# A change to a kernel

A Trainium2 kernel in Tile for eight cores. Each change is traced through the code before it is run; then its result is given, and at the end why.

## The inputs

From the reference program:

~~~python
D_MODEL = 2048
BATCH = 1
SEQ = 256
DEPTH = 2
DEC_BATCH = 1
DEC_SEQ = 512
PAST_LEN = 128
HEAD_DIM = 64
N_HEADS_TOTAL = D_MODEL // HEAD_DIM
H_C = N_HEADS_TOTAL // 4
H_A = (N_HEADS_TOTAL - H_C) // 2
H_B = N_HEADS_TOTAL - H_C - H_A
KV_A = H_A // 4
KV_B = H_B // 4
KV_C = H_C // 4
C_PATTERNS = ((128, 1), (512, 4), (2048, 16))
N_C_GROUPS = len(C_PATTERNS)
D_MIX = (H_A + H_B + H_C) * HEAD_DIM
BLOCK = 128
WIN_A = 128
GRID_W = 64
ROPE_THETA = 10000.0
T5_BUCKETS = 32
T5_MAX_DISTANCE = 1024
N_BIAS_HEADS = H_A + N_C_GROUPS * H_C
RMS_EPS = 1e-6
NEG_INF = -1e30
SPLIT_SIZES = (
    H_A * HEAD_DIM, KV_A * HEAD_DIM, KV_A * HEAD_DIM, H_A * HEAD_DIM,
    H_B * HEAD_DIM, KV_B * HEAD_DIM, KV_B * HEAD_DIM, H_B * HEAD_DIM,
    N_C_GROUPS * H_C * HEAD_DIM, N_C_GROUPS * KV_C * HEAD_DIM, N_C_GROUPS * KV_C * HEAD_DIM, H_C * HEAD_DIM,
)
D_IN_PROJ = sum(SPLIT_SIZES)
kernel_name = "hybrid_parallel_group_encoder"
_drawn_inputs = setup_float32
def setup_float32(seed: int = 0) -> dict:
    key = jax.random.key(0)
    ks = jax.random.split(key, 13)
    f32 = jnp.float32
    return {
        "x_prompt": jax.random.normal(ks[0], (BATCH, SEQ, D_MODEL), f32),
        "x_sample": jax.random.normal(ks[1], (DEC_BATCH, DEC_SEQ, D_MODEL), f32),
        "ln_g": 1.0 + 0.05 * jax.random.normal(ks[2], (DEPTH, D_MODEL), f32),
        "w_in": jax.random.normal(ks[3], (DEPTH, D_MODEL, D_IN_PROJ), f32) * D_MODEL ** -0.5,
        "q_norm_a": 1.0 + 0.05 * jax.random.normal(ks[4], (DEPTH, HEAD_DIM), f32),
        "k_norm_a": 1.0 + 0.05 * jax.random.normal(ks[5], (DEPTH, HEAD_DIM), f32),
        "sink_a": 0.5 * jax.random.normal(ks[6], (DEPTH, H_A), f32),
        "q_norm_b": 1.0 + 0.05 * jax.random.normal(ks[7], (DEPTH, HEAD_DIM), f32),
        "k_norm_b": 1.0 + 0.05 * jax.random.normal(ks[8], (DEPTH, HEAD_DIM), f32),
        "q_norm_c": 1.0 + 0.05 * jax.random.normal(ks[9], (DEPTH, HEAD_DIM), f32),
        "k_norm_c": 1.0 + 0.05 * jax.random.normal(ks[10], (DEPTH, HEAD_DIM), f32),
        "rel_bias": 0.1 * jax.random.normal(ks[11], (T5_BUCKETS, N_BIAS_HEADS), f32),
        "w_out": jax.random.normal(ks[12], (DEPTH, D_MIX, D_MODEL), f32) * D_MIX ** -0.5,
    }
def setup_float32(seed=0):
    import zlib
    import numpy as np
    out = dict(_drawn_inputs(seed))
    spreads = {}
    factors = {'ln_g': 6.004,
     'q_norm_a': 8.0,
     'k_norm_a': 8.0,
     'sink_a': 8.0,
     'q_norm_b': 8.0,
     'k_norm_b': 8.0,
     'q_norm_c': 8.0,
     'k_norm_c': 8.0,
     'rel_bias': 8.0}
    for name, (base, spread) in spreads.items():
        noise = np.random.default_rng([zlib.crc32(name.encode()), seed]).standard_normal(out[name].shape)
        drawn = base * np.exp(spread * noise) if base else spread * noise
        out[name] = jnp.asarray(drawn.astype(out[name].dtype))
    for name, factor in factors.items():
        out[name] = (out[name] * factor).astype(out[name].dtype)
    return out
def setup_inputs():
    return {k: jnp.asarray(v).astype(jnp.bfloat16) for k, v in setup_float32(0).items()}
~~~

## The kernel

This version passes the check below. Parts that the changes do not touch are left out, as marked.

~~~python
import contextlib
import math
import numpy as np
import ml_dtypes
import concourse.bass as bass
from concourse import mybir
dt = mybir.dt
ALU = mybir.AluOpType
ACTF = mybir.ActivationFunctionType
AX = mybir.AxisListType
F32, F32R, F16, BF = dt.float32, dt.float32r, dt.float16, dt.bfloat16
ALL = [list(range(8))]
EPS = 1e-6
NEG = -1e30
TOK = 768
NCH = 16
S_U2 = 1.0 / 64.0
# ... lines 18 to 22 left out
def _bucket(rel):
    half, me = 16, 8
# ... lines 25 to 89 left out
def kernel(tc, ins, outs):
# ... lines 91 to 95 left out
    rem = within(pid - hi * 4, 0, 3)
    jj = within(pid // 2 - hi * 2, 0, 1)
    cj = pid // 6
    half = within(pid - (pid // 2) * 2, 0, 1)
# ... lines 100 to 102 left out
    SB = tc.tile_pool(name="sb", bufs=1)
    UP = tc.tile_pool(name="up", bufs=1)
    ST = tc.tile_pool(name="st", bufs=1)
    WK = tc.tile_pool(name="wk", bufs=2)
    PB = tc.tile_pool(name="pb", bufs=5, space=bass.MemoryType.PSUM)
    PX = tc.tile_pool(name="px", bufs=3, space=bass.MemoryType.PSUM)
    DR = tc.tile_pool(name="dr", bufs=1, space=bass.MemoryType.DRAM)
    with SB as sb, UP as up, WK as wk, PB as pb, PX as px, DR as dr, contextlib.ExitStack() as es_:
# ... lines 111 to 114 left out
        id16 = sb.tile([128, 128], F16, name="id16", tag="id16")
# ... lines 116 to 134 left out
        with nc.allow_non_contiguous_dma(reason="small"):
# ... lines 136 to 158 left out
        for c in range(4):
            for k in range(4):
                kt = c * 4 + k
                ps = px.tile([128, TOK], BF, name="pst", tag="aux")
# ... lines 163 to 179 left out
        gln = sb.tile([2, 6, 256], BF, name="gln", tag="rb")
        nc.gpsimd.memset(gln[:], -NEG)
        pl = px.tile([4, 7 * NW], F32, name="pl", tag="aux")
        nc.tensor.matmul(pl[:], rbf[:, 0:4], oh[:], start=True, stop=True)
        nc.vector.tensor_copy(out=ln[:, :, 127 - WT:128 + WT], in_=pl[:].rearrange("p (d t) -> p d t", t=NW))
        pl2 = px.tile([2, 385], F32, name="pl2", tag="aux")
# ... lines 186 to 188 left out
        LD = dr.tile([4 * 1792 + 1536 + 512], BF, name="lines", tag="lines")
        w_in, w_out = ins["w_in"], ins["w_out"]
        def load_w(l, hook=None):
# ... lines 192 to 196 left out
            qo = ab_base + 192 * rem
            qc = [3840 + 512 * g + 64 * pid for g in range(3)]
            pieces = [
                [(0, ko[0], 64), (64, ko[1], 64)],
                [(0, ko[2], 64), (64, vo[2], 64)],
                [(0, vo[0], 64), (64, vo[1], 64)],
                [(0, qo, 64), (64, qc[0], 64)],
                [(0, qo + 64, 64), (64, qc[1], 64)],
                [(0, qo + 128, 64), (64, qc[2], 64)],
# ... lines 206 to 219 stand in the diff
            nc.sync.dma_start(out=wo[:, :, 0, :], in_=ab[0:128])
            nc.sync.dma_start(out=wo[0:64, :, 1, :], in_=ab[128:192])
# ... lines 222 to 228 stand in the diff
            def win(o, P, D, J):
                v = LD[o:o + D * 256].rearrange("(o d j) -> o d j", o=1, j=256)[:, :, 0:J]
                a = list(list(x) for x in v.ap)
                return bass.AP(v.tensor, v.offset, [[1, P]] + a[1:])
            tab = sb.tile([128, 28, 128], BF, name="tab", tag="tab")
            nc.sync.dma_start(out=tab[:], in_=win(0, 128, 28, 128))
            tp = sb.tile([128, 28, 64], BF, name="tabp", tag="tabp")
            tg = sb.tile([128, 4, 128], BF, name="tg", tag="tg")
            nc.sync.dma_start(out=tg[:], in_=win(7168 + 256, 128, 4, 128))
            tgp = sb.tile([128, 5, 64], BF, name="tgp", tag="tgp")
# ... lines 239 to 244 left out
        bones = sb.tile([128, 128], F32R, name="bones", tag="bones")
        nc.vector.tensor_copy(out=bones[:], in_=bo32[:])
        ones32 = sb.tile([128, 128], F32, name="ones32", tag="ones32")
        nc.vector.memset(ones32[:], 1.0)
        onesr = sb.tile([128, 128], F32R, name="onesr", tag="onesr")
        nc.vector.tensor_copy(out=onesr[:], in_=ones32[:])
        ones_s = sb.tile([128, 128], F32R, name="ones_s", tag="ones_s")
        nc.vector.tensor_scalar(out=ones_s[:], in0=ones32[:], scalar1=1.0 / (16 * 2048), scalar2=None, op0=ALU.mult)
        pn = px.tile([128, 14], BF, name="pn", tag="aux")
        nc.tensor.transpose(pn[:], nt[:], idb[0:14, 0:14])
        nvf = sb.tile([128, 14], F32, name="nvf", tag="nvf")
        nc.vector.tensor_copy(out=nvf[:], in_=pn[:])
# ... lines 257 to 264 stand in the diff
                    nc.vector.tensor_scalar(out=s3[:], in0=s2[:], scalar1=-1.0, scalar2=None, op0=ALU.mult)
                    sinks.append((s2, s3))
            gl2f = sb.tile([128, 2], F32, name="gl2f", tag="gl2f")
            nc.vector.tensor_scalar(out=gl2f[:], in0=nvf[:, 12:14], scalar1=S_U2, scalar2=None, op0=ALU.mult)
            return gl2f
        sinks = []
        SWAP = [(i + 16) % 32 for i in range(32)]
        qgain, kgain = [], []
        for l in range(2):
            nv = {n: nvf[:, 2 * i + l:2 * i + l + 1] for i, n in enumerate(("ka", "kb", "kc", "qa", "qb", "qc"))}
            ga = sb.tile([128, 2], F32, name=f"qg{l}", tag=f"qg{l}")
            t1 = wk.tile([128, 2], F32, name="t1", tag="tiny")
            nc.vector.tensor_scalar(out=t1[0:64, 0:1], in0=nv["qa"][0:64], scalar1=flags[0:64, 0:1], scalar2=-0.125, op0=ALU.mult, op1=ALU.mult)
            nc.vector.tensor_scalar(out=t1[0:64, 1:2], in0=nv["qb"][0:64], scalar1=flags[0:64, 1:2], scalar2=-0.125, op0=ALU.mult, op1=ALU.mult)
            nc.vector.tensor_tensor(out=ga[0:64, 0:1], in0=t1[0:64, 0:1], in1=t1[0:64, 1:2], op=ALU.add)
            nc.vector.tensor_scalar(out=ga[64:128, 0:1], in0=nv["qc"][64:128], scalar1=-0.125, scalar2=None, op0=ALU.mult)
            nc.vector.stream_shuffle(out=ga[:, 1:2], in_=ga[:, 0:1], mask=SWAP)
            qgain.append(ga)
            ka = sb.tile([128, 2], F32, name=f"kg{l}", tag=f"kg{l}")
            t3 = wk.tile([128, 3], F32, name="t3", tag="tiny3")
            for i, n in enumerate(("ka", "kb", "kc")):
                nc.vector.tensor_scalar(out=t3[:, i:i + 1], in0=nv[n], scalar1=flags[:, 3 + i:4 + i], scalar2=None, op0=ALU.mult)
            nc.vector.reduce_sum(out=ka[:, 0:1], in_=t3[:], axis=AX.X)
            nc.vector.stream_shuffle(out=ka[:, 1:2], in_=ka[:, 0:1], mask=SWAP)
            kgain.append(ka)
        kty = within(jj - cj, 0, 1)
        def rope_load(l):
            out = []
            for nm, N, gains in (("k", 384, kgain[l]), ("q", TOK, qgain[l])):
                for cs, g in (("cos", 0), ("sin", 1)):
                    P = 64 if nm == "q" else 128
# ... lines 296 to 301 left out
                    src = cst[cs][bass.ds(kty, 1), :, bass.ds(half * 384, 384)] if nm == "k" else cst[cs][bass.ds(hi, 1), 0:64, :]
                    nc.scalar.dma_start(out=b[:P, :N], in_=src.rearrange("o p t -> (o p) t"))
                    out.append((t, b, P, N, gains[:, g:g + 1]))
            return out
        def rope_scale(l, loaded, which):
            for t, b, P, N, g in loaded[2 * which:2 * which + 2]:
                nc.scalar.activation(out=t[:P, 0:N], in_=b[:P, :N], func=ACTF.Copy, scale=g[:P, :])
        rts0 = rope_load(0)
        def stats(pss, s):
            eb = sb.tile([1, TOK], F32R, name="epsb", tag="epsb")
            epb = sb.tile([128, 1], F32, name="epb", tag="epb")
            nc.vector.memset(epb[:], EPS * s * s)
            rb = sb.tile([128, TOK], F32, name="rb", tag="rb")
            for ps, a, b in pss:
                nc.vector.tensor_scalar(out=eb[:, a:b], in0=ps[0:1, :b - a], scalar1=EPS, scalar2=EPS * s * s, op0=ALU.add, op1=ALU.mult)
                nc.scalar.activation(out=rb[:, a:b], in_=ps[:, :b - a], func=ACTF.Ln, scale=s * s, bias=epb[:])
            nc.scalar.activation(out=rb[:], in_=rb[:], func=ACTF.Exp, scale=-0.5)
            return eb, rb
        def stats0():
            ms = sb.tile([128, 6], F32, name="ms", tag="ms")
            nc.vector.reduce_sum(out=ms[:], in_=ms4[:], axis=AX.X)
            dg = wk.tile([128, 6, 128], F32R, name="dg", tag="sqr")
            for b in range(6):
                nc.vector.tensor_scalar(out=dg[:, b, :], in0=id32[:], scalar1=ms[:, b:b + 1], scalar2=1.0 / 2048, op0=ALU.mult, op1=ALU.mult)
            pss = []
            for a, b in ((0, 256), (256, TOK)):
# ... lines 328 to 334 stand in the diff
        xres = sb.tile([128, 2, TOK], F32, name="xres", tag="xres")
        def load_res():
            xo = wk.tile([128, 6, 256], BF, name="xo", tag="rr")
            cs = bass.ds(pid * 256, 256)
            for b in range(2):
                nc.sync.dma_start(out=xo[b * 64:b * 64 + 64, 0:2, :], in_=XR[0][b][:, :, cs])
            nc.sync.dma_start(out=xo[:, 2:6, :], in_=XR[1][:, :, cs])
            for t in range(2):
                ps = px.tile([128, TOK], BF, name="pst", tag="aux")
# ... lines 344 to 365 stand in the diff
                    nc.tensor.matmul(acc[:, :b - a], lw(kt), u[:, kt, a:b], start=kt == 0, stop=kt == NCH - 1)
# ... lines 367 to 372 stand in the diff
        def rev(ap):
            v = ap.rearrange("p (b c) -> p b c", c=128)
# ... lines 375 to 381 stand in the diff
            r = wk.tile([128, TOK], F32, name="r", tag="rr")
            def ssq(a, b):
                ps = px.tile([128, 512], F32, name="pss", tag="aux")
                nc.tensor.matmul(ps[:, :b - a], bones[:], sq[:, a:b], start=True, stop=False)
                nc.tensor.matmul(ps[:, :b - a], onesr[0:1, :], ebrow(a, b), start=False, stop=True)
                nc.scalar.activation(out=r[:, a:b], in_=ps[:, :b - a], func=ACTF.Ln)
            pend = None
            for piece in pieces:
                if pend is not None:
                    ssq(*pend)
                    pend = None
                if piece is not None:
                    ps, a, b = piece
                    nc.scalar.activation(out=sq[:, a:b], in_=ps, func=ACTF.Square)
# ... lines 396 to 421 stand in the diff
        def layer(l, u, weights, get_stats, rts):
            wts, wo = weights
            hsl = bass.ds(half * 384, 384)
# ... lines 425 to 468 stand in the diff
                    yield
                gc = wk.tile([128, TOK], F16, name="gc", tag="w768")
                nc.vector.tensor_scalar(out=gc[:], in0=gr[:], scalar1=-40.0, scalar2=None, op0=ALU.max)
                yield
                ge = wk.tile([128, TOK], F32, name="ge", tag="rr")
                nc.scalar.activation(out=ge[:], in_=gc[:], func=ACTF.Exp, scale=-1.0)
                nc.scalar.activation(out=ge[:], in_=ge[:], func=ACTF.Ln, bias=1.0)
                gs = wk.tile([128, TOK], F16, name="gs", tag="rr")
                nc.scalar.activation(out=gs[:], in_=ge[:], func=ACTF.Exp, scale=-1.0)
# ... lines 478 to 487 stand in the diff
            KB = ktt[:].bitcast(F32) if l == 0 else ktt[:]
            sdc = hi * 2 + 4
            for i in range(3):
                x64 = within((rem * 3 + i) // 4, 0, 2) * 64
                nc.sync.dma_start(out=KB[0:64, i, :].rearrange("p (h t) -> p h t", h=2), in_=kd[bass.ds(hi * 2, 2), bass.ds(x64, 64), :].rearrange("h r t -> r h t"))
            for h_ in range(2):
                nc.sync.dma_start(out=KB[64:128, :, h_ * 384:h_ * 384 + 384], in_=kd[bass.ds(sdc + h_, 1), :, :].rearrange("o (x r) t -> r (o x) t", x=3))
            for h_ in range(2):
                for i in range(3):
                    x64 = within((rem * 3 + i) // 4, 0, 2) * 64
                    vsrc = vall[:, bass.ds(hi * 2 + h_, 1), :].rearrange("p o (b c) -> p (o b) c", c=192)
                    nc.gpsimd.tensor_copy(out=V[:, h_ * 3:h_ * 3 + 3, i, :], in_=vsrc[:, :, bass.ds(x64, 64)])
                vsrc = vall[:, bass.ds(sdc + h_, 1), :].rearrange("p o (b c d) -> p (o b) c d", c=3, d=64)
# ... lines 501 to 507 stand in the diff
            tab, tabp, tg, tgp = TABS
            class Unit:
                def __init__(self, nq, pw, strips, nkb, vmap, ph, mt, qc0, snk, mix, post=None):
                    self.a = (nq, pw, strips, nkb, vmap, ph, mt, qc0, snk, mix)
                    self.post = post
                def A(self):
                    nq, pw, strips, nkb, vmap, ph, mt, qc0, snk, mix = self.a
                    self.p = wk.tile([128, 1024], F16, name="p", tag="p", bufs=4)
                    self.den = wk.tile([128, 2], F32, name="den", tag="den", bufs=8)
                    self.nm = wk.tile([128, 2], F32, name="nm", tag="nm", bufs=8)
                    self.same = sum(len(x[2]) for x in strips) != nq
                    if self.same:
                        m0 = wk.tile([128, 2], F32, name="m0", tag="m0", bufs=8)
                    exps = []
                    gi = 0
                    for si, (mms, bias, groups) in enumerate(strips):
                        s = pb.tile([128, 512], F32, name="s", tag="sc")
                        for c0, n, qb, i, ks in mms:
                            p0 = (i // 3) * 64
                            nc.tensor.matmul(s[:, c0:c0 + n], qt[i % 3][p0:p0 + 64, qb * 128:qb * 128 + 128], kt[i % 3][p0:p0 + 64, ks:ks + n], start=True, stop=True)
                        for (jq, c0, w, pc), bs in zip(groups, bias):
                            sv = s[:, c0:c0 + w]
                            if len(bs.shape) == 3:
                                sv = sv.rearrange("p (a b) -> p a b", a=bs.shape[1])
                            if self.same:
                                acc = m0[:, 0:1] if si == 0 else self.nm[:, 0:1]
                                init = -NEG if si == 0 else m0[:, 0:1]
                            else:
                                acc = self.nm[:, gi:gi + 1]
                                init = -NEG if snk is None else snk[1]
                            nc.vector.tensor_tensor_reduce(out=sv, in0=bs, in1=sv, scale=1.0, scalar=init, op0=ALU.add, op1=ALU.min, accum_out=acc)
                            exps.append((s, jq, c0, w, pc, gi))
                            gi += 1
                    for s, jq, c0, w, pc, g in exps:
                        nc.scalar.activation(out=self.p[:, pc:pc + w], in_=s[:, c0:c0 + w], func=ACTF.Exp, bias=self.nm[:, jq:jq + 1], scale=-1.0, accum_out=self.den[:, g:g + 1])
                    if snk is not None:
                        self.es = wk.tile([128, 2], F32, name="es", tag="es", bufs=8)
                        nc.scalar.activation(out=self.es[:, 0:nq], in_=self.nm[:, 0:nq], func=ACTF.Exp, bias=snk[0])
                def C(self):
                    nq, pw, strips, nkb, vmap, ph, mt, qc0, snk, mix = self.a
                    den = self.den
                    if snk is not None:
                        nc.vector.tensor_tensor(out=den[:, :nq], in0=den[:, :nq], in1=self.es[:, :nq], op=ALU.add)
                    elif self.same:
                        nc.vector.tensor_tensor(out=den[:, 0:1], in0=den[:, 0:1], in1=den[:, 1:2], op=ALU.add)
                    ri = wk.tile([128, 2], F32, name="ri", tag="ri", bufs=8)
                    nc.vector.reciprocal(out=ri[:, :nq], in_=den[:, :nq])
                    self.dg = wk.tile([128, 2, 128], F16, name="dgh", tag="dgh", bufs=3)
                    for jq in range(nq):
                        nc.vector.tensor_scalar(out=self.dg[:, jq, :], in0=j16[:], scalar1=ri[:, jq:jq + 1], scalar2=None, op0=ALU.mult)
                def D(self):
# ... lines 559 to 561 left out
                    self.pt = wk.tile([128, 6, 256], F16, name="pt", tag="pt", bufs=2)
                    per = 512 // Q
                    for k0 in range(0, nkb, per):
                        kn = min(per, nkb - k0)
                        pp = px.tile([128, 512], F32, name="pp", tag="aux")
                        for k in range(kn):
                            for jq in range(nq):
                                nc.tensor.matmul(pp[:, k * Q + jq * 128:k * Q + jq * 128 + 128], p[:, jq * pw + (k0 + k) * 128:jq * pw + (k0 + k) * 128 + 128], dg[:, jq, :], start=True, stop=True)
# ... lines 570 to 576 stand in the diff
                def E(self):
                    nq, pw, strips, nkb, vmap, ph, mt, qc0, snk, mix = self.a
                    Q = nq * 128
                    y = px.tile([128, 256], F32, name="y", tag="aux")
                    nmm = len(vmap)
                    for m, (k, blk, slot, q0, q1) in enumerate(vmap):
                        nc.tensor.matmul(y[ph:ph + 64, q0:q1], V[:, blk, slot, :], self.pt[:, k, q0:q1], start=m == 0, stop=m == nmm - 1)
                    mc = qc0 - 256 if qc0 >= 256 else qc0
                    nc.vector.scalar_tensor_tensor(out=mix[ph:ph + 64, mt, mc:mc + Q], in0=y[ph:ph + 64, 0:Q], scalar=S_MIX, in1=sg[mt][ph:ph + 64, qc0:qc0 + Q], op0=ALU.mult, op1=ALU.mult)
                    if self.post is not None:
                        self.post()
            def run_units(units, t0, t1, filler):
# ... lines 589 to 602 stand in the diff
            fl = lambda ap: ap.rearrange("p a b -> p (a b)")
            TB = lambda i, r: fl(tab[:, 7 * i + 3 - r:7 * i + 7 - r, :])
            TP = lambda i, b: fl(tabp[:, 7 * i + 2 - 2 * b:7 * i + 6 - 2 * b, :])
            SK = lambda i: (sinks[l][0][:, i:i + 1], sinks[l][1][:, i:i + 1])
# ... lines 607 to 620 left out
            mixS = late.tile([128, 2, 512], F16, name=f"mixS{l}", tag="mixS")
            mixP = late.tile([128, 2, 256], F16, name=f"mixP{l}", tag="mixP")
            if l == 0:
                for b in range(2):
                    t = sb.tile([128, 512], BF, name=f"tpc{b}", tag=f"tpc{b}")
# ... lines 626 to 628 left out
                    TPC.append(t)
            mall = up.tile([128, 8, 2, TOK], F16, name=f"mall{l}", tag=f"mall{l}", offset=0)
            box = []
            cnt = []
            def send(k):
                def f():
                    cc = box[0]
                    out, src = ((mall[:, :, 0, 256:TOK], mixS[:, 0, :]), (mall[:, :, 1, 256:TOK], mixS[:, 1, :]), (mall[:, :, :, 0:256], mixP[:]))[k]
                    pat = "R p t -> S p R t" if k < 2 else "R p a t -> S p R a t"
                    cnt.append(cc.remote_dma_broadcast_einops(out, src, remote_sem=cc.sems[k], repeat=pat))
# ... lines 639 to 648 stand in the diff
            with tc.collective(replica_groups=ALL, shared_outs=[mall[:]], sems=3) as cc:
                box.append(cc)
                units[5].post = send(0)
                run_units(units, 5, len(units) + 3, None)
                cc.wait_inc(cc.sems[0], cnt[0], acquire=[mall[:, :, 0, 256:TOK]])
                cc.wait_inc(cc.sems[1], cnt[1], acquire=[mall[:, :, 1, 256:TOK]])
                cc.wait_inc(cc.sems[2], cnt[2], acquire=[mall[:, :, :, 0:256]])
# ... lines 656 to 658 left out
        rope_scale(1, rts1, 0)
        rope_scale(1, rts1, 1)
        weights1 = load_w(1)
        u2 = up.tile([128, 8, 2, TOK], F16, name="u2", tag="u2", offset=24576)
        pall = wk.tile([128, TOK], F32, name="pall", tag="w768")
        with tc.collective(replica_groups=ALL, shared_outs=[u2[:], pall[:]], sems=2) as cc:
            ns = []
            for pi, (c0, c1, mx_) in enumerate(((256, TOK, "mixS"), (0, 256, "mixP"))):
                N = c1 - c0
                u2l = late.tile([128, 2, N], F16, name=f"u2l{pi}", tag=mx_)
                sqs = []
                for t in range(2):
                    acc = pb.tile([128, 512], F32, name="acc", tag="sc")
                    for k in range(16):
                        nc.tensor.matmul(acc[:, :N], wo[:, k // 2, k % 2, t * 128:(t + 1) * 128], mall[:, k // 2, k % 2, c0:c1], start=k == 0, stop=k == 15)
                    nc.vector.scalar_tensor_tensor(out=xres[:, t, c0:c1], in0=acc[:, :N], scalar=1.0 / S_MIX, in1=xres[:, t, c0:c1], op0=ALU.mult, op1=ALU.add)
                    nc.scalar.activation(out=u2l[:, t, :], in_=xres[:, t, c0:c1], func=ACTF.Copy, scale=gl2f_[0][:, t:t + 1])
                    sq = wk.tile([128, TOK], F32R, name="sq", tag="sqr")
                    nc.gpsimd.tensor_tensor(out=sq[:, :N], in0=xres[:, t, c0:c1], in1=xres[:, t, c0:c1], op=ALU.mult)
                    sqs.append(sq)
                part = wk.tile([16, 512], F32, name="part", tag="rr")
                ps = px.tile([128, 512], F32, name="pss", tag="aux")
                for t in range(2):
                    nc.tensor.matmul(ps[:, :N], onesr[:], sqs[t][:, :N], start=t == 0, stop=t == 1)
                nc.vector.tensor_copy(out=part[:, :N], in_=ps[0:16, :N])
                n = cc.remote_dma_broadcast_einops(u2[:, :, :, c0:c1], u2l[:], remote_sem=cc.sems[pi], repeat="R p a t -> S p R a t")
                n += cc.remote_dma_broadcast_einops(pall[:, c0:c1], part[:, :N], remote_sem=cc.sems[pi], repeat="R p c -> S (R p) c")
                ns.append((n, c0, c1))
            for pi, (n, c0, c1) in enumerate(ns):
                cc.wait_inc(cc.sems[pi], n, acquire=[u2[:, :, :, c0:c1], pall[:, c0:c1]])
        def stats1():
            pallr = wk.tile([128, TOK], F32R, name="pallr", tag="sqr")
            nc.vector.tensor_copy(out=pallr[:], in_=pall[:])
            pss = []
            for a, b in ((256, TOK), (0, 256)):
# ... lines 694 to 700 stand in the diff
        xf = late.tile([128, 6, 256], BF, name="xf", tag="kt")
        with tc.collective(replica_groups=ALL, shared_outs=[oall[:]], sems=6) as cc:
            ns = []
            for b in (2, 3, 4, 5, 0, 1):
                ps = px.tile([128, 256], F32, name="pso", tag="aux")
                for k in range(16):
                    nc.tensor.matmul(ps[:], mall[:, k // 2, k % 2, b * 128:(b + 1) * 128], wo[:, k // 2, k % 2, :], start=k == 0, stop=k == 15)
                xt = px.tile([128, 256], F32, name="xt", tag="aux")
                for t in range(2):
                    nc.tensor.transpose(xt[:, t * 128:(t + 1) * 128], xres[:, t, b * 128:(b + 1) * 128], id32[:])
                xs_ = wk.tile([128, 256], F32, name="xs_", tag="rr")
                nc.scalar.copy(out=xs_[:], in_=xt[:])
                nc.vector.scalar_tensor_tensor(out=xf[:, b, :], in0=ps[:], scalar=1.0 / S_MIX, in1=xs_[:], op0=ALU.mult, op1=ALU.add)
                n = cc.remote_dma_broadcast_einops(oall[:, :, b, :], xf[:, b, :], remote_sem=cc.sems[b], repeat="R p c -> S p R c")
                ns.append((b, n))
            for b, n in ns:
                cc.wait_inc(cc.sems[b], n, acquire=[oall[:, :, b, :]])
# ... lines 718 to 723 left out
~~~

## The check

Each version is built for the chip and then run in the instruction-level simulator with its race detector on. The run must end, and the outputs must be finite and agree with the reference within bounds. A version can fail by a data race, a semaphore race, a deadlock, NaN or inf, wrong values, a read of memory that it has not written, or a refusal by the build. The simulator fills memory that was never written with NaN and refuses most reads of bytes that still belong to an earlier tile. Tile gives a tile its slot at its first write; tiles of one tag take their slots in the order in which the code first writes them, while other ready work may be reordered; a deadlock over slots is found when the kernel is built.

## Change 1, to the kernel above

~~~diff
--- before.py
+++ after.py
@@ -206,14 +206,14 @@
                 [(0, qo + 1152, 128)],
                 [(0, qo + 1280, 64), (64, 6144 + 64 * pid, 64)],
             ]
-            wts = []
-            for i, pc in enumerate(pieces):
+            wts = [None] * 8
+            for n_, i in enumerate((0, 1, 2, 3, 6, 4, 5, 7)):
+                if n_ == 6 and hook is not None:
+                    hook()
                 t = sb.tile([128, NCH, 128], BF, name=f"w{l}_{i}", tag="w", bufs=5)
-                for d0, c0, n in pc:
+                for d0, c0, n in pieces[i]:
                     nc.sync.dma_start(out=t[:, :, d0:d0 + n], in_=W[:, :, bass.ds(c0, n)])
-                wts.append(t)
-            if hook is not None:
-                hook()
+                wts[i] = t
             wo = sb.tile([128, 8, 2, 256], BF, name=f"wo{l}", tag="wo")
             ab = w_out[l][0:1536, bass.ds(pid * 256, 256)].rearrange("(r s) c -> s r c", s=192)
             cc_ = w_out[l][1536:2048, bass.ds(pid * 256, 256)].rearrange("(r s) c -> s r c", s=64)
@@ -222,7 +222,13 @@
             nc.sync.dma_start(out=wo[64:128, :, 1, :], in_=cc_)
             return wts, wo
         TABS = []
+        SKB = []
         def load_tables():
+            with nc.allow_non_contiguous_dma(reason="small"):
+                for l in range(2):
+                    sk = sb.tile([128, 3], BF, name=f"skb{l}", tag=f"skb{l}")
+                    nc.sync.dma_start(out=sk[:], in_=ins["sink_a"][l:l + 1, bass.ds(rem * 3, 3)].to_broadcast([128, 3]))
+                    SKB.append(sk)
             nc.sync.dma_start(out=LD[0:4 * 1792].rearrange("(p l) -> p l", p=4), in_=ln[:].rearrange("p d t -> p (d t)"))
             for k in range(2):
                 nc.sync.dma_start(out=LD[7168 + 768 * k:7168 + 768 * k + 768].rearrange("(p l) -> p l", p=1), in_=gln[k:k + 1, 3 * k:3 * k + 3, :].rearrange("p d t -> p (d t)"))
@@ -257,8 +263,7 @@
         def load_sinks():
             with nc.allow_non_contiguous_dma(reason="small"):
                 for l in range(2):
-                    sk = sb.tile([128, 3], BF, name=f"skb{l}", tag=f"skb{l}")
-                    nc.gpsimd.dma_start(out=sk[:], in_=ins["sink_a"][l:l + 1, bass.ds(rem * 3, 3)].to_broadcast([128, 3]))
+                    sk = SKB[l]
                     s2 = sb.tile([128, 3], F32, name=f"sk{l}", tag=f"sk{l}")
                     nc.vector.tensor_scalar(out=s2[:], in0=sk[:], scalar1=flags[:, 0:1], scalar2=flags[:, 2:3], op0=ALU.mult, op1=ALU.add)
                     s3 = sb.tile([128, 3], F32, name=f"nsk{l}", tag=f"nsk{l}")
@@ -328,7 +333,7 @@
                 ps = px.tile([128, 512], F32, name="msb", tag="aux")
                 nc.tensor.matmul(ps[:, :b - a], onesr[:], dg[:, a // 128:b // 128, :].rearrange("p b t -> p (b t)"), start=True, stop=True)
                 pss.append((ps, a, b))
-            return stats(pss, 1.0)
+            return pss, 1.0
         es_.close()
         es_.__enter__()
         late = es_.enter_context(tc.tile_pool(name="late", bufs=1, reuse_waits="tile"))
@@ -344,22 +349,23 @@
                 for b in range(6):
                     nc.tensor.transpose(ps[:, b * 128:(b + 1) * 128], xo[:, b, t * 128:(t + 1) * 128], idb[:])
                 nc.vector.tensor_copy(out=xres[:, t, :], in_=ps[:])
-        def proj(l, wt, u, dyn):
-            if l == 0:
-                wr = []
-                for q in range(4):
-                    t = wk.tile([128, 4, 128], F32R, name="wr", tag="wr", bufs=5)
-                    nc.gpsimd.tensor_copy(out=t[:], in_=wt[:, q * 4:q * 4 + 4, :])
-                    wr.append(t)
-                lw = lambda kt: wr[kt // 4][:, kt % 4, :]
-            else:
-                lw = lambda kt: wt[:, kt, :]
-            if dyn:
-                acc = pb.tile([128, 512], F32, name="acc", tag="sc")
-                for kt in range(NCH):
-                    nc.tensor.matmul(acc[:, 0:384], lw(kt), u[:, kt, bass.ds(half * 384, 384)], start=kt == 0, stop=kt == NCH - 1)
-                yield (acc[:, 0:384], 0, 384)
-                return
+        def casts(l, wt, eng):
+            if l:
+                return lambda kt: wt[:, kt, :]
+            wr = []
+            for q in range(4):
+                t = wk.tile([128, 4, 128], F32R, name="wr", tag="wr", bufs=5)
+                eng.tensor_copy(out=t[:], in_=wt[:, q * 4:q * 4 + 4, :])
+                wr.append(t)
+            return lambda kt: wr[kt // 4][:, kt % 4, :]
+        def mm_kv(lw, u):
+            acc = pb.tile([128, 512], F32, name="acc", tag="sc")
+            for kt in range(NCH):
+                nc.tensor.matmul(acc[:, 0:384], lw(kt), u[:, kt, bass.ds(half * 384, 384)], start=kt == 0, stop=kt == NCH - 1)
+            return acc[:, 0:384]
+        def proj(l, wt, u, eng, lw=None):
+            if lw is None:
+                lw = casts(l, wt, eng)
             for a, b in ((256, TOK), (0, 256)):
                 acc = pb.tile([128, 512], F32, name="acc", tag="sc")
                 for kt in range(NCH):
@@ -367,6 +373,19 @@
                     if kt in ((5, 10) if a else (7,)):
                         yield None
                 yield (acc[:, :b - a], a, b)
+        def chain(gens):
+            prev = None
+            for g in gens:
+                for _ in range(5):
+                    next(g)
+                    if prev is not None:
+                        next(prev, None)
+                    yield
+                if prev is not None:
+                    drain(prev)
+                prev = g
+            for _ in prev:
+                yield
         def drain(g):
             for _ in g:
                 pass
@@ -375,7 +394,8 @@
             a = [list(x) for x in v.ap]
             a[-1][0] = -1
             return bass.AP(v.tensor, v.offset + 127, a)
-        def normed_g(l, pieces, N, ebrow, cosg, sing, dst, P, extra=None):
+        def normed_g(l, pieces, ebrow, cosg, sing, dst, teng):
+            N, P = TOK, 64
             RD = F32 if l == 0 else F16
             sq = wk.tile([128, TOK], F32R, name="sq", tag="sqr")
             raw = wk.tile([128, TOK], RD, name="raw", tag="w768")
@@ -396,26 +416,20 @@
                     nc.scalar.copy(out=raw[:, a:b], in_=ps)
                     pend = (a, b)
                 yield
-            if extra is not None:
-                extra(raw)
             ssq(*pend)
             yield
             r2 = r if l == 0 else wk.tile([128, TOK], F16, name="r2", tag="rr")
             t1 = wk.tile([128, TOK], RD, name="t1q", tag="w768")
-            (nc.gpsimd if l == 0 and N == TOK else nc.vector).tensor_tensor(out=t1[:P, :N], in0=raw[:P, :N], in1=cosg[:P, :N], op=ALU.mult)
+            teng.tensor_tensor(out=t1[:P, :N], in0=raw[:P, :N], in1=cosg[:P, :N], op=ALU.mult)
             sh = wk.tile([128, TOK], RD, name="sh", tag="sqr")
             nc.vector.stream_shuffle(out=sh[:P, :N], in_=raw[:P, :N], mask=SWAP)
             nc.vector.tensor_tensor(out=sh[:P, :N], in0=sh[:P, :N], in1=sing[:P, :N], op=ALU.mult)
             nc.vector.tensor_tensor(out=t1[:P, :N], in0=t1[:P, :N], in1=sh[:P, :N], op=ALU.add)
             nc.scalar.activation(out=r2[:, :N], in_=r[:, :N], func=ACTF.Exp, scale=-0.5)
             yield
-            D = dst.shape[0]
-            if N == TOK:
-                blk = lambda ap: ap.rearrange("p (b c) -> p b c", c=128)
-                nc.vector.tensor_tensor(out=rev(dst[:P]), in0=blk(t1[:P, :N]), in1=blk(r2[:P, :N]), op=ALU.mult)
-                nc.vector.scalar_tensor_tensor(out=rev(dst[P:D]), in0=blk(raw[P:D, :N]), scalar=qgain[l][P:D, 0:1], in1=blk(r2[P:D, :N]), op0=ALU.mult, op1=ALU.mult)
-            else:
-                nc.vector.tensor_tensor(out=dst, in0=t1[:D, :N], in1=r2[:D, :N], op=ALU.mult)
+            blk = lambda ap: ap.rearrange("p (b c) -> p b c", c=128)
+            nc.vector.tensor_tensor(out=rev(dst[:P]), in0=blk(t1[:P, :N]), in1=blk(r2[:P, :N]), op=ALU.mult)
+            nc.vector.scalar_tensor_tensor(out=rev(dst[P:128]), in0=blk(raw[P:128, :N]), scalar=qgain[l][P:128, 0:1], in1=blk(r2[P:128, :N]), op0=ALU.mult, op1=ALU.mult)
             yield
         gl2f_ = []
         TPC = []
@@ -425,44 +439,17 @@
             KD = F32 if l == 0 else F16
             QD = F32R if l == 0 else F16
             ckg, skg, cqg, sqg = [x[0] for x in rts]
-            if l == 0:
-                rope_scale(l, rts, 0)
             kA = sb.tile([128, 384], KD, name=f"kA{l}", tag="kA")
             kB = sb.tile([64, 384], KD, name=f"kB{l}", tag="kB")
             vA = sb.tile([128, 384], F16, name=f"vA{l}", tag="vA")
             vB = sb.tile([128, 384], F16, name=f"vB{l}", tag="vB")
-            ebk = lambda a, b: eb[0:1, hsl]
-            acc0 = next(proj(l, wts[0], u, True))
-            eb, rb = get_stats()
-            rbk = wk.tile([128, 384], F32, name="rbk", tag="rbk", bufs=1)
-            nc.scalar.copy(out=rbk[:], in_=rb[:, hsl])
-            drain(normed_g(l, iter([acc0]), 384, ebk, ckg, skg, kA[:], 128))
-            drain(normed_g(l, proj(l, wts[1], u, True), 384, ebk, ckg, skg, kB[:], 64,
-                           extra=lambda raw: nc.vector.tensor_tensor(out=vB[64:128, :], in0=raw[64:128, 0:384], in1=rbk[64:128, :], op=ALU.mult)))
-            acc = next(proj(l, wts[2], u, True))
-            nc.vector.tensor_tensor(out=vA[:], in0=acc[0], in1=rbk[:], op=ALU.mult)
-            vs = sb.tile([128, 3, 192], F16, name=f"vs{l}", tag="vs")
-            pv = px.tile([128, 3, 192], F16, name="pv", tag="aux")
-            for b in range(3):
-                nc.tensor.transpose(pv[:, b, 0:128], vA[:, b * 128:(b + 1) * 128], id16[:])
-                nc.tensor.transpose(pv[:, b, 128:192], vB[64:128, b * 128:(b + 1) * 128], id16[64:128, 64:128])
-            nc.vector.tensor_copy(out=vs[:], in_=pv[:])
-            kd = dr.tile([8, 192, 384], KD, name=f"kd{l}", tag=f"kd{l}")
-            vall = late.tile([128, 8, 576], F16, name=f"vall{l}", tag="vall")
-            with tc.collective(replica_groups=ALL, shared_outs=[kd[:], vall[:]], sems=1) as cc:
-                (sm,) = cc.sems
-                n = cc.remote_dma_broadcast_einops(kd[:, 0:128, :], kA[:], remote_sem=sm, repeat="R p c -> S R p c")
-                n += cc.remote_dma_broadcast_einops(kd[:, 128:192, :], kB[:], remote_sem=sm, repeat="R p c -> S R p c")
-                n += cc.remote_dma_broadcast_einops(vall[:], vs[:].rearrange("p a b -> p (a b)"), remote_sem=sm, repeat="R p c -> S p R c")
-                cc.wait_inc(sm, n, acquire=[kd[:], vall[:]])
-            ebq = lambda a, b: eb[0:1, a:b]
             qt = [late.tile([128, TOK], QD, name=f"qt{i}_{l}", tag=f"qt{i}") for i in range(3)]
             sg = [late.tile([128, TOK], F16, name=f"sg{i}_{l}", tag=f"sg{i}") for i in range(2)]
-            def do_q(i):
-                return normed_g(l, proj(l, wts[3 + i], u, False), TOK, ebq, cqg, sqg, qt[i][:], 64)
-            def do_g(i):
+            def do_q(i, ceng, teng, lw=None):
+                return normed_g(l, proj(l, wts[3 + i], u, ceng, lw), lambda a, b: eb[0:1, a:b], cqg, sqg, qt[i][:], teng)
+            def do_g(i, ceng):
                 gr = wk.tile([128, TOK], F16, name="gr", tag="w768")
-                for piece in proj(l, wts[6 + i], u, False):
+                for piece in proj(l, wts[6 + i], u, ceng):
                     if piece is not None:
                         ps, a, b = piece
                         nc.vector.tensor_tensor(out=gr[:, a:b], in0=ps, in1=rb[:, a:b], op=ALU.mult)
@@ -478,10 +465,82 @@
                 yield
                 nc.vector.tensor_tensor(out=sg[i][:], in0=gr[:], in1=gs[:], op=ALU.mult)
                 yield
-            if l == 0:
-                rope_scale(l, rts, 1)
-            drain(do_q(0))
-            drain(do_g(0))
+            kd = dr.tile([8, 192, 384], KD, name=f"kd{l}", tag=f"kd{l}")
+            vall = late.tile([128, 8, 576], F16, name=f"vall{l}", tag="vall")
+            ET = mybir.EngineType
+            with tc.collective(replica_groups=ALL, shared_outs=[kd[:], vall[:]], sems=2) as cc:
+                with tc.manual_schedule(engines={ET.PE, ET.DVE, ET.Activation, ET.Pool}):
+                    lws = [casts(l, wts[i], nc.gpsimd) for i in (0, 1, 2, 3)]
+                    a0 = mm_kv(lws[0], u)
+                    a1 = mm_kv(lws[1], u)
+                    pss, s_u = get_stats()
+                    if l == 0:
+                        rope_scale(l, rts, 0)
+                    def kv_in(acc):
+                        sq = wk.tile([128, TOK], F32R, name="sq", tag="sqr")
+                        raw = wk.tile([128, TOK], KD, name="raw", tag="w768")
+                        nc.scalar.activation(out=sq[:, 0:384], in_=acc, func=ACTF.Square)
+                        nc.scalar.copy(out=raw[:, 0:384], in_=acc)
+                        return sq, raw
+                    def kv_rope(raw, P):
+                        t1 = wk.tile([128, TOK], KD, name="t1q", tag="w768")
+                        nc.vector.tensor_tensor(out=t1[:P, 0:384], in0=raw[:P, 0:384], in1=ckg[:P, 0:384], op=ALU.mult)
+                        sh = wk.tile([128, TOK], KD, name="sh", tag="sqr")
+                        nc.vector.stream_shuffle(out=sh[:P, 0:384], in_=raw[:P, 0:384], mask=SWAP)
+                        nc.vector.tensor_tensor(out=sh[:P, 0:384], in0=sh[:P, 0:384], in1=skg[:P, 0:384], op=ALU.mult)
+                        nc.vector.tensor_tensor(out=t1[:P, 0:384], in0=t1[:P, 0:384], in1=sh[:P, 0:384], op=ALU.add)
+                        return t1
+                    def kv_ssq(sq):
+                        ps = px.tile([128, 512], F32, name="pss", tag="aux")
+                        nc.tensor.matmul(ps[:, 0:384], bones[:], sq[:, 0:384], start=True, stop=False)
+                        nc.tensor.matmul(ps[:, 0:384], onesr[0:1, :], eb[0:1, hsl], start=False, stop=True)
+                        r = wk.tile([128, TOK], F32, name="r", tag="rr")
+                        nc.scalar.activation(out=r[:, 0:384], in_=ps[:, 0:384], func=ACTF.Ln)
+                        r2 = r if l == 0 else wk.tile([128, TOK], F16, name="r2", tag="rr")
+                        nc.scalar.activation(out=r2[:, 0:384], in_=r[:, 0:384], func=ACTF.Exp, scale=-0.5)
+                        return r2
+                    sq0, raw0 = kv_in(a0)
+                    eb, rb = stats(pss, s_u)
+                    rbk = wk.tile([128, 384], F32, name="rbk", tag="rbk", bufs=1)
+                    nc.scalar.copy(out=rbk[:], in_=rb[:, hsl])
+                    a2 = mm_kv(lws[2], u)
+                    r0 = kv_ssq(sq0)
+                    t0 = kv_rope(raw0, 128)
+                    nc.vector.tensor_tensor(out=kA[:], in0=t0[:, 0:384], in1=r0[:, 0:384], op=ALU.mult)
+                    n = cc.remote_dma_broadcast_einops(kd[:, 0:128, :], kA[:], remote_sem=cc.sems[0], repeat="R p c -> S R p c")
+                    sq1, raw1 = kv_in(a1)
+                    q0g = do_q(0, None, nc.vector, lws[3])
+                    next(q0g)
+                    r1 = kv_ssq(sq1)
+                    nc.vector.tensor_tensor(out=vB[64:128, :], in0=raw1[64:128, 0:384], in1=rbk[64:128, :], op=ALU.mult)
+                    t1 = kv_rope(raw1, 64)
+                    nc.vector.tensor_tensor(out=kB[:], in0=t1[:64, 0:384], in1=r1[:64, 0:384], op=ALU.mult)
+                    n += cc.remote_dma_broadcast_einops(kd[:, 128:192, :], kB[:], remote_sem=cc.sems[0], repeat="R p c -> S R p c")
+                    nc.vector.tensor_tensor(out=vA[:], in0=a2, in1=rbk[:], op=ALU.mult)
+                    if l == 0:
+                        rope_scale(l, rts, 1)
+                    next(q0g)
+                    next(q0g)
+                    vs = sb.tile([128, 3, 192], F16, name=f"vs{l}", tag="vs")
+                    pv = px.tile([128, 3, 192], F16, name="pv", tag="aux")
+                    for b in range(3):
+                        nc.tensor.transpose(pv[:, b, 0:128], vA[:, b * 128:(b + 1) * 128], id16[:])
+                        nc.tensor.transpose(pv[:, b, 128:192], vB[64:128, b * 128:(b + 1) * 128], id16[64:128, 64:128])
+                    nc.vector.tensor_copy(out=vs[:], in_=pv[:])
+                    nv_ = cc.remote_dma_broadcast_einops(vall[:], vs[:].rearrange("p a b -> p (a b)"), remote_sem=cc.sems[1], repeat="R p c -> S p R c")
+                    next(q0g)
+                    next(q0g)
+                    g0g = do_g(0, nc.vector)
+                    for _ in range(5):
+                        next(g0g)
+                        next(q0g, None)
+                    q1g = do_q(1, nc.vector, nc.vector)
+                    for _ in range(5):
+                        next(q1g)
+                        next(g0g, None)
+                    drain(q1g)
+                cc.wait_inc(cc.sems[0], n, acquire=[kd[:]])
+                cc.wait_inc(cc.sems[1], nv_, acquire=[vall[:]])
             ktt = late.tile([128, 3, TOK], QD, name=f"kt_{l}", tag="kt")
             kt = [ktt[:, i, :] for i in range(3)]
             V = late.tile([128, 6, 6, 64], F16, name=f"V{l}", tag="V")
@@ -501,7 +560,6 @@
                 nc.gpsimd.tensor_copy(out=V[:, h_ * 3:h_ * 3 + 3, 3:6, :], in_=vsrc)
             if l == 0:
                 gl2f_.append(load_sinks())
-            drain(do_q(1))
             if l == 0:
                 load_res()
             ev = [0]
@@ -570,7 +628,7 @@
                         dst = self.pt[:, k0:k0 + kn, 0:Q]
                         src = pp[:, 0:kn * Q].rearrange("p (k q) -> p k q", q=Q)
                         ev[0] += 1
-                        if ev[0] % 2 == 0:
+                        if ev[0] % 3 == 0:
                             nc.vector.tensor_copy(out=dst, in_=src)
                         else:
                             nc.scalar.copy(out=dst, in_=src)
@@ -589,14 +647,14 @@
                 n = len(units)
                 with tc.manual_schedule(engines={mybir.EngineType.PE, mybir.EngineType.DVE, mybir.EngineType.Activation}):
                     for t in range(t0, t1):
+                        if t < n:
+                            units[t].A()
+                        if 0 <= t - 1 < n:
+                            units[t - 1].C()
                         if 0 <= t - 3 < n:
                             units[t - 3].E()
                         if 0 <= t - 2 < n:
                             units[t - 2].D()
-                        if t < n:
-                            units[t].A()
-                        if 0 <= t - 1 < n:
-                            units[t - 1].C()
                         if filler is not None:
                             next(filler, None)
                             next(filler, None)
@@ -639,10 +697,7 @@
                 return f
             units = ab_s(0) + ab_s(1) + ab_s(2) + [c_s(r, send(1) if r == 3 else None) for r in range(4)] + [ab_p(i) for i in range(3)] + [c_p(send(2))]
             units[3].post = None
-            def fill():
-                yield from do_q(2)
-                yield from do_g(1)
-            f = fill()
+            f = chain([do_q(2, nc.gpsimd, nc.gpsimd if l == 0 else nc.vector), do_g(1, nc.gpsimd)])
             run_units(units, 0, 5, f)
             with tc.manual_schedule(engines={mybir.EngineType.PE, mybir.EngineType.DVE, mybir.EngineType.Activation}):
                 drain(f)
@@ -694,7 +749,7 @@
                 ps = px.tile([128, 512], F32, name="msb", tag="aux")
                 nc.tensor.matmul(ps[:, :b - a], ones_s[:], pallr[:, a:b], start=True, stop=True)
                 pss.append((ps, a, b))
-            return stats(pss, S_U2)
+            return pss, S_U2
         wo, mall = layer(1, u2[:].rearrange("p r a t -> p (r a) t"), weights1, stats1, rts1)
         oall = up.tile([128, 8, 6, 256], BF, name="oall", tag="oall", offset=24576)
         os_ = outs[0].rearrange("o (i r) c -> r (o i) c", r=4), outs[1].rearrange("o (i r) c -> r (o i) c", r=4)
~~~

### Trace

1. Hunks in order.
 - `load_w`: the load order of tag `w` (bufs=5) becomes 0,1,2,3,6,4,5,7; `hook()` moves to before the seventh load.
 - `load_tables`: the `skb0`/`skb1` loads move here on `nc.sync`, kept in `SKB`; `load_sinks` reads `SKB[l]`.
 - `stats0`, `stats1`: return `pss` and a scale, so two `aux` PSUM tiles stay live until `stats(...)`.
 - `proj` splits into `casts`, `mm_kv`, `proj`; `chain` is new.
 - `normed_g`: only N=768, P=64; `teng` picks the engine of the cos product.
 - `layer`: K/V, q0, g0 and q1 go into one collective with `sems=2`, inside `manual_schedule` of PE, DVE, Activation, Pool. Tags touched: `wr`, `w768`, `sqr`, `rr`, `sc`, `aux`.
 - `drain(do_q(1))` goes; copies out of `pp` split by `ev[0] % 3`; `run_units` now does A, C, E, D; the filler becomes `chain([do_q(2), do_g(1)])`.

2. Weight order. Consumption is 0,1,2,3 (`lws`), then 6 (g0), 4 (q1), 5 (q2), 7 (g1), the load order exactly. The sixth load (weight 4) takes weight 0's slot, freed by the four Pool casts in layer 0 and by `a0` in layer 1. Neither needs the hook's tables. This closes on `for n_, i in enumerate((0, 1, 2, 3, 6, 4, 5, 7))`.

3. `SKB[l]` in `load_sinks`: is it filled first? The fill is in `load_tables`, and the call that passes the hook is in left-out lines. `load_sinks` runs in layer 0 after the collective, and the same layer needs `TABS`, whose tiles `load_tables` makes. No fault is visible in print.

4. Tag `wr`, bufs=5, layer 0. Pool issues 16 casts, tiles 0..15. Tile 5 needs tile 0 released by `a0`; tile 12 needs tile 7 (`a1`); tiles 13..15 need 8..10 (`a2`). PE reaches `a2` after `a0`, `a1` and the statistics matmuls; none of these needs the later casts. g0's casts on DVE, tiles 16..19, reuse the slots of tiles 11..14. Tile 17 needs tile 12, last read in q0's second pass. All of q0's matmuls are written before `g0g` starts (five `next(q0g)`: 1+2+2). This closes.

5. Tags `sc` and `aux`. `a0`, `a1`, `a2` and q0's two accumulators fill the five `sc` slots; g0's first takes `a0`'s, read by `kv_in(a0)` long before. In `aux` (3 slots), two `msb` tiles stay live until `stats(pss, s_u)`, which is written before the first `kv_ssq`. Both close.

6. Tag `sqr`, bufs=2, in write order: `dg` (or `pallr`), sq0, sh0, sq1, sh1, q0's `sq`, q0's `sh`. sh0 needs `dg`, released by the statistics matmuls. sq1 needs sq0, released by the first `kv_ssq`. sh1 needs sh0, an earlier DVE read. q0's `sq` needs sq1, released by `kv_ssq(sq1)`, written after the first `next(q0g)` and before the third, where `Square` writes. This closes.

7. Tag `w768`. The pool is `WK = tc.tile_pool(name="wk", bufs=2)`, and neither `raw`, `t1q`, `gr` nor `gc` overrides it, so there are two slots. First writes on the K side: raw0, t0, raw1, t1. In layer 1 `pall` comes ahead of them and is released by the `pallr` copy before t0. raw1 takes raw0's slot after the shuffle of raw0; t1 takes t0's after the `kA` product. This part closes.

8. q0 by hand. `proj` yields None at kt 5, None at kt 10, the accumulator of (256,768), None at kt 7, the accumulator of (0,256): five items. The loop in `normed_g` yields after each.
 - next 3: `Square` and `nc.scalar.copy(out=raw[...])` first write q0's `raw`, in raw1's old slot.
 - next 5: the second part of `raw`.
 - next 6: the loop ends, `ssq(*pend)`, yield.
 - next 7: `teng.tensor_tensor(out=t1[:P, :N]...)`, with `teng` = `nc.vector`: first write of q0's `t1q`, in the slot of K's t1, free after the `kB` product. Yield.
 - next 8: `in0=blk(t1[:P, :N])` and `in0=blk(raw[P:128, :N])`, the last reads of `t1q` and `raw`, both on `nc.vector`.
 Five nexts are done before `g0g` begins.

9. Are `w768` slots free when g0 writes `gr`? The loop is `next(g0g)` then `next(q0g, None)`. `do_g` also yields once per item, since its `yield` stands inside the `for`.
 - Round 1: g0 runs its DVE casts and kt 0..5; q0 next 6.
 - Round 2: g0 runs kt 6..10; q0 next 7, which writes `t1q`. Both slots now belong to q0's `raw` and `t1q`.
 - Round 3: g0 reaches its first accumulator: `nc.vector.tensor_tensor(out=gr[:, a:b], in0=ps, in1=rb[:, a:b], op=ALU.mult)`, the first write of `gr`, a third tile of `w768`. Only after it, in the same round, comes q0 next 8 with the last reads of `raw` and `t1q`.

10. Can the two DVE groups swap? DVE is in `engines={ET.PE, ET.DVE, ET.Activation, ET.Pool}`, the manual schedule, so DVE keeps the written order. The `gr` write waits for a slot. Both slots wait for the two products of next 8, which stand behind the `gr` write on the same queue. The Trainium skill states VectorE's queue as strict FIFO, so the chip has no way round it either. No earlier release exists: `t1` has its sole read outside next 7 in next 8, and so does `raw[P:128]`. The cycle closes on itself in layer 0, whatever the timing.

11. Was this present before? The old code had `drain(do_q(0))` and then `drain(do_g(0))`, and `fill()` ran `do_q(2)` to its end before `do_g(1)`. `gr` was always written after q's last product, so two slots sufficed. The interleaving is what adds a third live tile.

12. Remaining places. `chain` has the same shape: q2 gets five nexts, then g1's round 3 writes `gr` before q2's next 8, again with DVE manual. This is a second instance. In q1 against g0, g0's next 6 writes `gc` beside `gr`, its next 7 reads `gc`, and q1's `raw` is first written in round 3, after that read; this closes. In `run_units`, A,C,E,D leaves C before the D of the same unit. The two semaphores each have their own count, `n` and `nv_`; no mixed count is seen.

13. Weighing. The riskiest accesses that close are the `wr` casts and the `sqr` tiles. The fault that does not close is the `w768` slot: two slots, three live tiles, with the release queued behind the waiter on DVE. It is certain on every schedule, does not depend on data, and is found while slots are assigned, so it comes before any run. The forecast is a deadlock over slots, reported by the build.

Verdict before the run: it deadlocks (chance of passing: 6 in 100).

### Result

The version deadlocked.

~~~text
concourse.bass_interp.DeadlockException: Deadlock detected!
Tile gr_680 (needed by I-717, InstTensorTensor from kernel.py::455) is waiting for a slot of tag 'w768' of pool 'wk' (bufs=2); all of that tag's slots are held by raw_608, t1q_705.
Tile mall0_870 (needed by I-1136, InstRemoteDMABroadcastHostgenTriggerAnt from kernel.py::704) is waiting for a slot of tag 'mall0' (without tag= or offset=, a tile's tag is its name) of pool 'up' (bufs=1); live tiles on the bytes of that tag's free slots: u1_170.
If the tiles on a line above must be live at the same time, raise bufs= for their tag or give some of them another tag.
If tiles on the same bytes must be live at the same time, give one of them other bytes, for example with offset= or a larger ring window.
Core 0, ins I-718, InstTensorTensor from kernel.py::431 deadlocked waiting for instruction I-717, InstTensorTensor from kernel.py::455 to start in instruction I-718
Core 0, ins I-719, InstTensorScalarPtr from kernel.py::432 deadlocked waiting for instruction I-718, InstTensorTensor from kernel.py::431 to start in instruction I-719
Core 0, ins I-737, InstTensorTensor from kernel.py::455 deadlocked waiting for instruction I-719, InstTensorScalarPtr from kernel.py::432 to start in instruction I-737
Core 0, ins I-742, InstTensorCopy from kernel.py::358 deadlocked waiting for instruction I-737, InstTensorTensor from kernel.py::455 to start in instruction I-742
Core 0, ins I-744, InstTensorCopy from kernel.py::358 deadlocked waiting for instruction I-742, InstTensorCopy from kernel.py::358 to start in instruction I-744
Core 0, ins I-746, InstTensorCopy from kernel.py::358 deadlocked waiting for instruction I-744, InstTensorCopy from kernel.py::358 to start in instruction I-746
Core 0, ins I-750, InstMatmult from kernel.py::372 deadlocked waiting for instruction I-742, InstTensorCopy from kernel.py::358 to complete in instruction I-750
[cut]
~~~

## Trying a fix

Steps 9 and 10: gr_680, needed by I-717, finds both 'w768' slots held by raw_608 and t1q_705, whose last readers are I-718 and I-719 behind it on VectorE. mall0_870 waits downstream on u1_170. Step 12's `chain` has the same order, so both loops must advance the q generator first.

~~~diff
--- before.py
+++ after.py
@@ -378,7 +378,7 @@
             for g in gens:
                 for _ in range(5):
-                    next(g)
                     if prev is not None:
                         next(prev, None)
+                    next(g)
                     yield
                 if prev is not None:
@@ -533,6 +533,6 @@
                     g0g = do_g(0, nc.vector)
                     for _ in range(5):
+                        next(q0g, None)
                         next(g0g)
-                        next(q0g, None)
                     q1g = do_q(1, nc.vector, nc.vector)
                     for _ in range(5):
~~~

q's eighth next now precedes g's third, so `raw` and `t1q` have their last reads before `gr` is written; two slots suffice in both loops. The q1 against g0 loop keeps its order: `gc` is read in round 2, before q1's `raw` in round 3. No tile or byte is added. The remaining risk is a fault hidden behind the build's stop, such as a slot in the left-out rope lines or a race in the two-semaphore collective. Chance of passing: 77 in 100.

The patched version passed the check.

The pass confirms that two `w768` slots serve both generators once q's last products come before `gr` (the patched version was not run on a chip). The patch cures the fault for the check, drops no interleaving and only reverses the turns within a round. "both loops must advance the q generator first" is too strong: the message also offers more `bufs=` or another tag. No run tested the `chain` hunk alone, so it is not proven; no further place shows the slip.

## Why change 1 failed

The deciding rule comes from the code: tag `w768` has two slots, and inside `manual_schedule` DVE keeps the written order, so a slot is never freed when its last read is a DVE instruction written behind the DVE instruction that first writes its next owner. The message shows that order: I-718 and I-719, the last readers, wait in turn behind I-717. Before the change, `drain(do_q(0))` ran to its end before `do_g(0)` began, and `fill()` kept the same order for `do_q(2)` and `do_g(1)`.

On a chip. The build stops while the instructions are being ordered, so no program exists and nothing reaches a chip.

The trace in hindsight. Steps 8 to 10 decided it. Step 4 is false in "All of q0's matmuls are written before `g0g` starts": `ssq(*pend)` at the sixth next adds two more, the `bones` and `onesr` ones. The projection matmuls, which matter for `wr`, are indeed all written by the fifth. Step 3 rested on left-out lines for the hook call; the patched version leaves those loads unchanged and passes. Step 12's second instance in `chain` follows by the same count, though no run showed it alone; the patched version does not have it, because `prev` is advanced before `g`. Step 12's reading that q1 against g0 closes is borne out: that loop is unchanged in the patched version. The passing build settles the doubts on `wr`, `sqr`, `sc` and `aux` slots for its order.

To carry over. When two generators are interleaved on an engine kept in written order, list the live tiles of each shared tag round by round against `bufs`, and check that the last read of the old tile does not stand behind the first write of the tile that needs its slot, either on that engine or through something the read waits for.
